# A change to a kernel

A Trainium2 kernel in Tile for eight cores. Each change is traced through the code before it is run; then its result is given, and at the end why.

## The inputs

From the reference program:

~~~python
D_MODEL = 2048
BATCH = 1
SEQ = 256
DEPTH = 1
GDN_HEADS = 8
GDN_DK = 128
GDN_DV = 128
GDN_CONV = 4
GDN_CHUNK = 64
FOX_HEADS = 8
FOX_DH = 128
FOX_BLOCK = 128
MEM_LEN = 256
MEM_HEADS = 4
MEM_DH = 256
D_FF = 4 * D_MODEL
N_BRANCH = 3
EPS = 1e-6
GDN_QK = GDN_HEADS * GDN_DK
GDN_V = GDN_HEADS * GDN_DV
GDN_QKV = 2 * GDN_QK + GDN_V
FOX_W = FOX_HEADS * FOX_DH
MEM_W = MEM_HEADS * MEM_DH
IN_SPLITS = (GDN_QKV, GDN_V, GDN_HEADS, GDN_HEADS, FOX_W, FOX_W, FOX_W, FOX_HEADS, MEM_W, N_BRANCH * D_MODEL)
D_IN = 2 * GDN_QK + 2 * GDN_V + 2 * GDN_HEADS + 3 * FOX_W + FOX_HEADS + MEM_W + N_BRANCH * D_MODEL
kernel_name = "hybrid_gdn_fox_memory_block"
_drawn_inputs = setup_float32
def setup_float32(seed: int = 0) -> dict:
    key = jax.random.key(0)
    ks = jax.random.split(key, 24)
    L, D = DEPTH, D_MODEL
    nrm = lambda k, shape, fan_in: jax.random.normal(k, shape, jnp.float32) * (fan_in ** -0.5)
    gain = lambda k, shape: 1.0 + 0.02 * jax.random.normal(k, shape, jnp.float32)
    a_log = jnp.log(jax.random.uniform(ks[5], (L, GDN_HEADS), jnp.float32, 1.0, 16.0))
    dt = jnp.exp(jax.random.uniform(ks[6], (L, GDN_HEADS), jnp.float32, np.log(1e-3), np.log(1e-1)))
    dt_bias = dt + jnp.log(-jnp.expm1(-dt))
    return {
        "x": jax.random.normal(ks[0], (BATCH, SEQ, D), jnp.float32),
        "mem": jax.random.normal(ks[1], (BATCH, MEM_LEN, D), jnp.float32),
        "g_mix": gain(ks[2], (L, D)),
        "w_in": nrm(ks[3], (L, D, D_IN), D),
        "conv_w": nrm(ks[4], (L, GDN_CONV, GDN_QKV), GDN_CONV),
        "a_log": a_log,
        "dt_bias": dt_bias,
        "gdn_norm_g": gain(ks[7], (L, GDN_DV)),
        "fox_b_f": jax.random.uniform(ks[8], (L, FOX_HEADS), jnp.float32, 1.0, 4.0),
        "fox_q_norm": gain(ks[9], (L, FOX_DH)),
        "fox_k_norm": gain(ks[10], (L, FOX_DH)),
        "g_mem": gain(ks[11], (L, D)),
        "w_mem_kv": nrm(ks[12], (L, D, 2 * MEM_W), D),
        "mem_q_norm": gain(ks[13], (L, MEM_DH)),
        "mem_k_norm": gain(ks[14], (L, MEM_DH)),
        "w_up_gdn": nrm(ks[15], (L, GDN_V, D), GDN_V),
        "w_up_fox": nrm(ks[16], (L, FOX_W, D), FOX_W),
        "w_up_mem": nrm(ks[17], (L, MEM_W, D), MEM_W),
        "w_out": nrm(ks[18], (L, D, D), D),
        "g_mlp": gain(ks[19], (L, D)),
        "w_ff1": nrm(ks[20], (L, D, D_FF), D),
        "w_ff2": nrm(ks[21], (L, D_FF, D), D_FF),
    }
def setup_float32(seed=0):
    import zlib
    import numpy as np
    out = dict(_drawn_inputs(seed))
    spreads = {}
    factors = {'g_mix': 4.197,
     'gdn_norm_g': 8.0,
     'fox_q_norm': 8.0,
     'fox_k_norm': 8.0,
     'g_mem': 8.0,
     'mem_q_norm': 8.0,
     'mem_k_norm': 8.0,
     'g_mlp': 3.354}
    for name, (base, spread) in spreads.items():
        noise = np.random.default_rng([zlib.crc32(name.encode()), seed]).standard_normal(out[name].shape)
        drawn = base * np.exp(spread * noise) if base else spread * noise
        out[name] = __import__('jax').numpy.asarray(drawn.astype(out[name].dtype))
    for name, factor in factors.items():
        out[name] = (out[name] * factor).astype(out[name].dtype)
    return out
def setup_inputs():
    return {k: jnp.asarray(v).astype(jnp.bfloat16) for k, v in setup_float32(0).items()}
~~~

## The kernel

This version passes the check below. Parts that the changes do not touch are left out, as marked.

~~~python
import numpy as np
import ml_dtypes
import concourse.bass as bass
from concourse import mybir
from concourse.replica_groups import get_hbm_peer
AF = mybir.ActivationFunctionType
ALU = mybir.AluOpType
AX = mybir.AxisListType
BF = mybir.dt.bfloat16
F32 = mybir.dt.float32
ALL = ("core_a", "core_b", "hbm")
EPS = 1e-6
def input_shard_spec():
    cols3 = (None, None, ALL)
    return {
        "g_mlp": (None, ALL),
        "a_log": (None, ALL), "dt_bias": (None, ALL), "fox_b_f": (None, ALL),
        "w_up_gdn": cols3, "w_up_fox": cols3, "w_up_mem": cols3,
        "w_out": cols3, "w_ff1": cols3,
        "w_ff2": (None, ALL, None),
    }
def _tables():
    i = np.arange(128)
    f = np.zeros((128, 4, 128), np.float32)
    f[:, 0] = np.eye(128)
    f[:, 1] = i[:, None] <= i[None, :]
    f[:, 2] = i[:, None] > i[None, :]
    f[:, 3] = np.where(i[None, :] <= i[:, None], 0.0, -1e30)
# ... lines 29 to 32 left out
    for l in range(7):
        w = 1 << l
        J, I = i[:, None], i[None, :]
        b[:, 3 + l] = (I // (2 * w) == J // (2 * w)) & ((I // w) % 2 == 1) & ((J // w) % 2 == 0)
    return f, b.astype(ml_dtypes.bfloat16)
def kernel(tc, ins, outs):
    nc = tc.nc
    V, S, G, T, D = nc.vector, nc.scalar, nc.gpsimd, nc.tensor, nc.sync
# ... lines 41 to 47 left out
    with tc.sbuf_pool(name="sb", bufs=1) as sb, tc.psum_pool(name="pb", bufs=3) as pb, \
            tc.psum_pool(name="pg", bufs=3) as pg, tc.psum_pool(name="po", bufs=2) as po:
        def st(shape, dt, name, **kw):
            return sb.tile(shape, dt, name=name, **kw)
        def big(name, shape=None, dt=F32):
            return pb.tile(shape or [128, 512], dt, name=name, tag="big")
        def chain(name, shape=None, dt=F32):
            return pg.tile(shape or [128, 512], dt, name=name, tag="chain")
        def small(name, shape=None, dt=F32):
            return po.tile(shape or [128, 512], dt, name=name, tag="small")
        loads = []
        def after(i, *prev):
            for p in prev:
                tc.add_manual_dep(i.ins, p.ins.name, dep_order, reason="order")
            return i
        win_n = [3]
        def row(*insts):
            for a, b in zip(insts, insts[1:]):
                after(b, a)
        def ld(out_, in_, hold=None):
            i = D.dma_start(out=out_, in_=in_).ins
            if hold is not None:
                tc.add_manual_dep(i, hold.ins.name, dep_sync, reason="hold")
            if loads:
                tc.add_manual_dep(i, loads[-1].name, dep_order, reason="load order")
            if len(loads) >= 5:
                tc.add_manual_dep(i, loads[-win_n[0]].name, dep_sync, reason="load window")
            loads.append(i)
        class Order:
            def __init__(self, eng):
                self.eng, self.last = eng, []
            def __getattr__(self, op):
                f = getattr(self.eng, op)
                def run(*a, **k):
                    i = after(f(*a, **k), *self.last)
                    self.last = [i]
                    return i
                return run
        pid = D.partition_id()
        par = pid % 2
        mine, theirs = par * 1024, 1024 - par * 1024
        hp = (pid // 2) * 256
        pidT = T.partition_id()
        own = (pidT % 2) * 128
        oth = 128 - own
        def rows_of(src, r0, n, c0, w):
            return src[bass.ds(r0, n), bass.ds(c0, w)].rearrange("(a p) f -> p a f", p=128)
        win, wkv = ins["w_in"][0], ins["w_mem_kv"][0]
        btab = st([128, 10, 128], BF, "btab")
        ftab = st([128, 4, 128], F32, "ftab")
        ident = btab[:, 0, :]
        rowx = st([16, 128], BF, "rowx")
        rowm = st([8, 128], BF, "rowm")
        rowb = st([9, 128], BF, "rowb")
        rowc = st([4, 3, 128], BF, "rowc")
        xt = [st([128, 2, 1024], BF, f"xt{i}", tag=f"xt{i}") for i in range(2)]
        Wqkv = st([128, 8, 3, 256], BF, "Wqkv", tag="wa")
        w24 = st([128, 8, 24], BF, "w24")
        pidg = G.partition_id()
        gmine = (pidg % 2) * 1024
        S.dma_start(out=btab[:, 0:1, :], in_=btab_d[:, 0:1, :])
        S.dma_start(out=rowx[:], in_=ins["g_mix"][0].rearrange("(a f) -> a f", f=128))
        S.preload_act_table_set("natural_log_exp_and_others")
        hb = st([128, 3], BF, "hb")
        for j, k in enumerate(("a_log", "dt_bias", "fox_b_f")):
            S.dma_start(out=hb[:, j:j + 1], in_=ins[k][:, :].to_broadcast([128, 1]))
        G.dma_start(out=rowm[:], in_=ins["g_mem"][0][bass.ds(gmine, 1024)].rearrange("(a f) -> a f", f=128))
        G.dma_start(out=rowc[:],
                    in_=ins["conv_w"][0].rearrange("k (s f) -> k s f", s=3)[:, :, bass.ds(pidg * 128, 128)])
        hot = st([128, 8], F32, "hot")
        G.dma_start(out=hot[:], in_=eye_d[bass.ds(pidg, 1), :].to_broadcast([128, 8]))
        G.dma_start(out=rowb[0:1, :], in_=ins["gdn_norm_g"][:, :])
        G.dma_start(out=rowb[1:2, :], in_=ins["fox_q_norm"][:, :])
        G.dma_start(out=rowb[2:3, :], in_=ins["fox_k_norm"][:, :])
        G.dma_start(out=rowb[3:5, :], in_=ins["mem_q_norm"][0].rearrange("(a f) -> a f", f=128))
        G.dma_start(out=rowb[5:7, :], in_=ins["mem_k_norm"][0].rearrange("(a f) -> a f", f=128))
        G.dma_start(out=rowb[7:9, :], in_=ins["g_mlp"][0].rearrange("(a f) -> a f", f=128))
        for tt in range(2):
            ld(xt[0][:, tt, :], ins["x"][0, tt * 128:tt * 128 + 128, bass.ds(mine, 1024)])
        for i in range(2):
            ld(Wqkv[:, 4 * i:4 * i + 4, 0, :], rows_of(win, mine + 512 * i, 512, hp + 1024, 256))
        for o, c0, n in ((0, 4096, 16), (16, 7184, 8)):
            D.dma_start(out=w24[:, :, o:o + n],
                        in_=win[bass.ds(mine, 1024), c0:c0 + n].rearrange("(a p) f -> p a f", p=128))
        ld(Wqkv[:, :, 1, :], rows_of(win, mine, 1024, hp, 256))
        ld(Wqkv[:, :, 2, :], rows_of(win, mine, 1024, hp + 2048, 256))
        ld(ftab[:], ftab_d[:, :, :])
        ld(btab[:, 1:, :], btab_d[:, 1:, :])
        win_n[0] = 2
        Wm = st([128, 8, 3, 256], BF, "Wm", tag="wm")
        ld(Wm[:, :, 0, :], rows_of(win, mine, 1024, hp + 7192, 256))
        mt = st([128, 2, 1024], BF, "mt", tag="mt")
        ld(mt[:], ins["mem"][0][:, bass.ds(mine, 1024)].rearrange("(t p) f -> p t f", p=128))
        ld(Wm[:, :, 1, :], rows_of(wkv, mine, 1024, hp, 256))
        ld(Wm[:, :, 2, :], rows_of(wkv, mine, 1024, hp + 1024, 256))
        Wz = st([128, 8, 4, 256], BF, "Wz", tag="wz")
        for j, c0 in ((2, 3072), (3, 6160), (0, 4112), (1, 5136)):
            ld(Wz[:, :, j, :], rows_of(win, mine, 1024, hp + c0, 256))
        for tt in range(2):
            ld(xt[1][:, tt, :], ins["x"][0, tt * 128:tt * 128 + 128, bass.ds(theirs, 1024)])
        xs = st([128, 2, 256], BF, "xs")
        D.dma_start(out=xs[:], in_=ins["x"][0][:, bass.ds(pid * 256, 256)].rearrange("(t p) f -> p t f", p=128))
        Wg = [None] * 3
        win_n[0] = 2
        for b in (2, 0, 1):
            Wg[b] = st([128, 16, 256], BF, f"Wg{b}", tag=f"f{b}")
            for i, r0 in enumerate((mine, theirs)):
                ld(Wg[b][:, 8 * i:8 * i + 8, :], rows_of(win, r0, 1024, pid * 256 + (8216 + 2048 * b), 256))
        def load_ff1(c, j, hold=None):
            ld(W1[j][:, c], ins["w_ff1"][0, 1024 * j:1024 * j + 1024, 256 * c:256 * c + 256].rearrange("(a p) f -> p a f", p=128),
               hold=hold)
        OT = [None] + [st([128, 8, 256], BF, f"OT{b}", tag=f"ot{b}") for b in (1, 2)]
        OA = [st([128, 8, 128], BF, f"OA{h}", tag=f"oa{h}") for h in range(2)]
        scR = st([128, 50], F32, "scR")
        kR = st([128, 256], BF, "kR")
        qvR = st([128, 2, 256], BF, "qvR")
        mR = st([128, 1024], F32, "mR", tag="mR")
        mvR = st([128, 258], F32, "mvR")
        YT = st([128, 2, 8, 256], BF, "YT")
        X2 = st([128, 2, 8, 256], BF, "X2")
        zvR = st([128, 2, 256], BF, "zvR")
        fR = st([128, 2, 256], F32, "fR", tag="fR")
        def collective(bufs, n):
            return tc.collective(replica_groups=[list(range(8))], shared_outs=[t[:] for t in bufs], sems=n)
        def gather(cc, sems, dst, src, a2a=False, pat=None):
            sem = sems.pop(0)
            if pat is None:
                pat = dict(rearrange="R p S f -> S p R f") if a2a else dict(repeat="R p f -> S p R f")
            inc = cc.remote_dma_broadcast_einops(dst, src, remote_sem=sem, **pat)
            cc.wait_inc(sem, inc, acquire=[dst])
        sent = []
        def swap(cc, sems, pairs, ns=2500):
            use = [sems.pop(0) for _ in pairs]
            for arm in tc.SwitchCoreId([mybir.EngineType.Pool], n=128):
                p = get_hbm_peer(arm.pa)
                for sem, (dst, src) in zip(use, pairs):
                    sent[:] = [cc.remote_dma(dst, src, remote_sem=sem, pid=p.peer_pid, routing_id=p.peer_routing_id,
                                             dma_engine_mask=p.peer_dma_mask)]
            for sem, (dst, _) in zip(use, pairs):
                cc.wait_inc(sem, bin(p.peer_dma_mask).count("1"), acquire=[dst], expected_ns=ns)
        with collective([OT[1], OT[2], *OA, scR, kR, qvR, mR, mvR, zvR, fR, YT, X2], 20) as cc:
            sems = list(cc.sems)
            ones = st([128, 128], BF, "ones")
            V.memset(ones[:], 1.0)
            onesf = st([128, 128], F32, "onesf")
            V.memset(onesf[:], 1.0)
            cst = st([128, 8], F32, "cst")
            V.memset(cst[:, 0:4], -0.5)
            V.memset(cst[:, 4:8], 0.5)
            pidv = V.partition_id()
            gpar, upper = (pidv % 2) * 8, pidv // 4
            gx = st([128, 24], F32, "gx")
            warm = st([128, 512], BF, "warm", tag="ctv")
# ... lines 201 to 204 left out
            def gcols(src, dst, name):
                n = src.shape[0]
                ps = small("gp" + name, [128, n], BF)
                T.transpose(ps[:], src[:], btab[:n, 0, :n])
                V.tensor_copy(dst, ps[:])
            ev = [None, None, None]
            seq = []
            def transposed(src, dst, g0, name, first=(), dfirst=(), pool=chain, VE=V, SE=S, on=None):
                for i in range(2):
                    ps = pool(f"tp{name}{i}", [128, 4, 256], BF)
                    for kb in range(4):
                        for tt in range(2):
                            c = (4 * i + kb) * 128
                            ev[2] = after(T.transpose(ps[:, kb, tt * 128:tt * 128 + 128], src[:, tt, c:c + 128], ident), *first)
                    d = dst[:, 4 * i:4 * i + 4, :]
                    g = gx[:, g0 + 4 * i:g0 + 4 * i + 4]
                    for kb in range(4):
                        if i == 0 and on is None:
                            ev[0] = after(VE.tensor_scalar(d[:, kb, :], ps[:, kb, :], g[:, kb:kb + 1], None, op0=ALU.mult), *dfirst)
                        else:
                            ev[1] = SE.activation(d[:, kb, :], ps[:, kb, :], AF.Copy, scale=g[:, kb:kb + 1])
            XT = st([128, 16, 256], BF, "XT", tag="xT")
            scS = st([128, 50], F32, "scS")
            junk = st([128, 1024], BF, "junk")
            for tt in range(2):
                S.activation(junk[:], xt[0][:, tt, :], AF.Square, accum_out=scS[:, 48 + tt:49 + tt])
            gxp = small("gxp", [128, 16], BF)
            T.transpose(gxp[:], rowx[:], btab[:16, 0, :16])
            VX, PX = Order(V), Order(T)
            for i in range(2):
                VX.tensor_copy(gx[:, 8 * i:8 * i + 8], gxp[:, bass.ds(gpar if i == 0 else 8 - gpar, 8)])
            xps = [chain(f"tpx0{i}", [128, n, 256], BF) for i, n in enumerate((4, 2, 2))]
            for tt in range(2):
                for c in range(8):
                    i, kb = (0, c) if c < 4 else (c // 2 - 1, c % 2)
                    PX.transpose(xps[i][:, kb, tt * 128:tt * 128 + 128], xt[0][:, tt, c * 128:c * 128 + 128], ident)
            for c in (4, 5, 0, 1, 2, 3, 6, 7):
                i, kb = (0, c) if c < 4 else (c // 2 - 1, c % 2)
# ... lines 243 to 247 left out
            def proj_t(j, off, ps):
                mms = [T.matmul(ps[:, :256], lhsT=Wqkv[:, kb, j, bass.ds(off, 128)], rhs=XT[:, kb, :],
                                start=kb == 0, stop=kb == 7) for kb in range(8)]
                if pj:
                    after(mms[0], *pj)
                pj[:] = [mms[-1]]
                return ps
            def add_t(ps, rec):
                return T.matmul(ps, lhsT=ident, rhs=rec, start=False, stop=True, skip_group_check=True)
# ... lines 257 to 259 left out
            for tt in range(2):
                for kb in range(8):
                    mm = T.matmul(sc[:, tt, :], lhsT=XT[:, kb, tt * 128:tt * 128 + 128], rhs=w24[:, kb, :],
                             start=kb == 0, stop=kb == 7)
                    after(mm, *pj)
            pj[:] = [mm]
            cw = small("cw", [128, 20], BF)
            for j in range(3):
                mm = T.transpose(cw[:, 4 * j:4 * j + 4], rowc[:, j, :], btab[:4, 0, :4])
                after(mm, *pj)
                pj[:] = [mm]
            mm = after(T.transpose(cw[:, 12:20], rowm[:], btab[:8, 0, :8]), *pj)
            pj[:] = [mm]
            VX.tensor_copy(scS[:, 0:48], sc[:].rearrange("p t c -> p (t c)"))
            swap(cc, sems, [(scR[:], scS[:])])
            cwf = st([128, 12], BF, "cwf")
            VX.tensor_copy(cwf[:], cw[:, 0:12])
# ... lines 277 to 279 left out
            VX.tensor_tensor(dw[:, 4 * j:4 * j + 4, :], btab[:, 0:1, :].to_broadcast([128, 4, 128]),
                                cwf[:, 4 * j:4 * j + 4].unsqueeze(2).to_broadcast([128, 4, 128]), op=ALU.mult)
            swap(cc, sems, [(kR[:], kS[:])])
            VX.tensor_copy(gx[:, 16:24], cw[:, 12:20])
            rst = st([128, 4], F32, "rst")
            V.tensor_tensor(rst[:, 0:2], scS[:, 48:50], scR[:, 48:50], op=ALU.add)
            V.tensor_scalar(rst[:, 0:2], rst[:, 0:2], 1.0 / 2048, EPS, op0=ALU.mult, op1=ALU.add)
            m2 = st([128, 4], F32, "m2")
            V.tensor_copy(m2[:, 0:2], rst[:, 0:2])
# ... lines 289 to 293 left out
            qvS = st([128, 2, 256], BF, "qvS")
            after(S.copy(qvS[:, 0, :], proj_t(1, oth, chain("qP"))[:, :256]), rexp)
            swap(cc, sems, [(qvR[:, 0, :], qvS[:, 0, :])])
            qps = proj_t(1, own, big("qps"))
            vcp = S.copy(qvS[:, 1, :], proj_t(2, oth, chain("vP"))[:, :256])
            rbp = small("rbp", [128, 256])
            for tt in range(2):
                mm = T.matmul(rbp[:, tt * 128:tt * 128 + 128], lhsT=rst[:, tt:tt + 1].to_broadcast([128, 128]),
                              rhs=ftab[:, 0, :], start=True, stop=True)
                after(mm, *pj)
                pj[:] = [mm]
            ak = after(add_t(kps[:, :256], kR[:]), mm)
            pj[:] = [ak]
            vps = proj_t(2, own, big("vps"))
            vpl = pj[0]
            swap(cc, sems, [(qvR[:, 1, :], qvS[:, 1, :])])
            for j in (2, 0):
                after(G.tensor_tensor(dw[:, 4 * j:4 * j + 4, :], btab[:, 0:1, :].to_broadcast([128, 4, 128]),
                                      cwf[:, 4 * j:4 * j + 4].unsqueeze(2).to_broadcast([128, 4, 128]), op=ALU.mult), *sent)
            def conv_in(ps, name):
                cp = st([128, 260], BF, "cp" + name)
                G.memset(cp[:, 0:3], 0.0)
                return cp, V.tensor_tensor(cp[:, 3:259], ps[:, :256], rbc[:], op=ALU.mult)
            def conv_mm(cp, j, name):
                c = (big if name == "v" else chain)("cv" + name)
                return c, [T.matmul(c[:, :256], lhsT=dw[:, 4 * j + i, :], rhs=cp[:, i:i + 256], start=i == 0, stop=i == 3)
                           for i in range(4)]
            def silu2(c, name):
                t = st([128, 256], F32, "ct" + name, tag="ct" + name)
                ta = S.activation(t[:], c[:, :256], AF.Tanh, scale=0.5)
                o = st([128, 256], BF, "cs" + name, tag="cs" + name)
                return o, ta, V.scalar_tensor_tensor(o[:], t[:], 1.0, c[:, :256], op0=ALU.add, op1=ALU.mult)
            rbc = st([128, 256], F32, "rbc")
            hbf = st([128, 3], F32, "hbf")
# ... lines 328 to 330 left out
            s24 = st([128, 2, 3, 8], F32, "s24")
            V.tensor_tensor(s24[:].rearrange("p t c h -> p (t c h)"), scS[:, 0:48], scR[:, 0:48], op=ALU.add)
            V.tensor_tensor(s24[:].rearrange("p t c h -> p (t c) h"), s24[:].rearrange("p t c h -> p (t c) h"),
                            hot[:].unsqueeze(1).to_broadcast([128, 6, 8]), op=ALU.mult)
            s6 = st([128, 2, 3], F32, "s6")
            V.tensor_reduce(s6[:].rearrange("p t c -> p (t c)"), s24[:].rearrange("p t c h -> p (t c) h"), axis=AX.X, op=ALU.add)
            sv = st([128, 2, 3], F32, "sv")
            V.tensor_tensor(sv[:], s6[:], rx.unsqueeze(2).to_broadcast([128, 2, 3]), op=ALU.mult)
            beta = st([128, 2], F32, "beta")
            sp = st([128, 2, 2], F32, "sp")
            V.tensor_scalar(sp[:, :, 0], sv[:, :, 1], hbf[:, 1:2], None, op0=ALU.add)
            V.tensor_scalar(sp[:, :, 1], sv[:, :, 2], hbf[:, 2:3], -1.0, op0=ALU.add, op1=ALU.mult)
            ab = st([128, 2, 2], F32, "ab")
            abi = V.scalar_tensor_tensor(ab[:], sp[:], -1.0, sp[:], op0=ALU.mult, op1=ALU.max)
            after(V.tensor_copy(rbc[:], rbp[:]), abi)
            ea = st([128, 1], F32, "ea")
            S.activation(ea[:], hbf[:, 0:1], AF.Exp)
            S.activation(ab[:], ab[:], AF.Exp, scale=-1.0)
            lnv = S.activation(ab[:], ab[:], AF.Ln, bias=1.0)
            after(vcp, lnv)
            V.scalar_tensor_tensor(sp[:], sp[:], 0.0, ab[:], op0=ALU.max, op1=ALU.add)
            gd = st([128, 2], F32, "gd")
            gdi = V.tensor_scalar(gd[:], sp[:, :, 0], ea[:], -1.0, op0=ALU.mult, op1=ALU.mult)
            spf = sp[:, :, 1]
            bt = after(S.activation(beta[:], sv[:, :, 0], AF.Tanh, scale=0.5), lnv)
            cpk, cpki = conv_in(kps, "k")
            cvk, ckm = conv_mm(cpk, 1, "k")
            row(vpl, ckm[0])
            Up = ftab[:, 1, :]
            gm = st([128, 2, 128], F32, "gm", tag="gm")
            gmi = [V.tensor_scalar(gm[:, tt, :], ftab[:, 2, :], gd[:, tt:tt + 1], None, op0=ALU.mult) for tt in range(2)]
            bti = V.tensor_scalar(beta[:], beta[:], 0.5, 0.5, op0=ALU.mult, op1=ALU.add)
            row(gdi, cpki, *gmi, bti)
            k2, tak, oki = silu2(cvk, "k")
            row(bt, tak)
            row(bti, oki)
            dp = small("dp", [128, 3, 128])
            dpm = [T.matmul(dp[:, 0, :], lhsT=gm[:, 0, :], rhs=Up, start=True, stop=True),
                   T.matmul(dp[:, 1, :], lhsT=gm[:, 1, :], rhs=Up, start=True, stop=True),
                   T.matmul(dp[:, 2, :], lhsT=gm[:, 0, :], rhs=onesf[:], start=True, stop=False),
                   T.matmul(dp[:, 2, :], lhsT=gd[:, 1:2].to_broadcast([128, 128]), rhs=Up, start=False, stop=True)]
            row(ckm[-1], *dpm)
            mvS = st([128, 258], F32, "mvS")
            nq = st([128, 4], F32, "nq")
            r2b = st([128, 2], F32, "r2b")
            eq = st([128, 2], F32, "eq")
            def products(idx, a):
                ps = chain(f"kk{idx}", [128, 3, 128])
                return ps, [T.matmul(ps[:, 0, :], lhsT=k2[:, 0:128], rhs=a[:, 0:128], start=True, stop=True),
                            T.matmul(ps[:, 1, :], lhsT=k2[:, 128:256], rhs=a[:, 128:256], start=True, stop=True),
                            T.matmul(ps[:, 2, :], lhsT=k2[:, 0:128], rhs=a[:, 128:256], start=True, stop=True)]
            def norms(idx, a):
                sq = st([128, 256], BF, f"sq{idx}", tag=f"sq{idx}")
                sqi = S.activation(sq[:], a[:], AF.Square)
                nqk = small(f"nqk{idx}", [128, 2])
                mm = [T.matmul(nqk[:, tt:tt + 1], lhsT=sq[:, tt * 128:tt * 128 + 128], rhs=ones[:, 0:1], start=True, stop=True)
                      for tt in range(2)]
                return sqi, mm, V.tensor_scalar(nq[:, idx:idx + 2], nqk[:], 4 * EPS, None, op0=ALU.add)
            aq = after(add_t(qps[:, :256], qvR[:, 0, :]), dpm[-1])
            cpq, cpqi = conv_in(qps, "q")
            row(oki, cpqi)
            kk, kkm = products(0, k2)
            sqk, nkm, nki = norms(0, k2)
            r2i = V.reciprocal(r2b[:], nq[:, 0:2])
            V.tensor_tensor(r2b[:], r2b[:], beta[:], op=ALU.mult)
            tpm = [chain(f"tpm{i}", [128, 4, 256], BF) for i in range(2)]
            tpt = [T.transpose(tpm[c // 4][:, c % 4, tt * 128:tt * 128 + 128], mt[:, tt, c * 128:c * 128 + 128], ident)
                   for c in range(8) for tt in range(2)]
            row(aq, *kkm, *nkm, *tpt)
            row(cpqi, nki, r2i)
            dte = st([128, 3, 128], F32, "dte")
            dtx = S.activation(dte[:], dp[:], AF.Exp)
            row(tak, sqk, dtx)
            dts = st([128, 2, 128], F32, "dts")
            dtsi = V.tensor_tensor(dts[:], dte[:, 0:2, :], btab[:, 1:2, :].to_broadcast([128, 2, 128]), op=ALU.mult)
            row(cpqi, dtsi)
            MT = st([128, 8, 256], BF, "MT", tag="MT")
            last = dtx
            for c in range(8):
                last = after(S.activation(MT[:, c, :], tpm[c // 4][:, c % 4, :], AF.Copy, scale=gx[:, 16 + c:17 + c]), last)
            seq[:] = [tpt[-1]]
            mS = st([128, 1024], F32, "mS", tag="xt0")
            def proj_n(act, rhs, n, tt, ps, chained=True, first=True):
                for kb in range(8):
                    mm = T.matmul(ps[:, :n], lhsT=act[:, kb, tt * 128:tt * 128 + 128], rhs=rhs(kb), start=kb == 0 and first, stop=kb == 7,
                                  skip_group_check=not first)
                    if kb == 0 and seq:
                        after(mm, seq[0])
                if chained:
                    seq[:] = [mm]
                return ps
            def mem_qk(w, act):
                ps = big(f"mqk{w}")
                for tt in range(2):
                    proj_n(act, lambda kb: Wm[:, kb, w, :], 256, tt, ps[:, tt * 256:tt * 256 + 256])
                    if w == tt == 0:
                        seq[:] = [after(add_t(vps[:, :256], qvR[:, 1, :]), *seq)]
                return ps
            def mem_out(w, ps, *prev):
                d = mS[:, 512 * w:512 * w + 512]
                after(S.copy(d[:, 0:256], ps[:, 0:256]), *prev)
                after(V.tensor_copy(d[:, 256:512], ps[:, 256:512]), *prev)
            mq0 = mem_qk(0, XT)
            CT = [st([128, 128], BF, f"CT{tt}") for tt in range(2)]
            for tt in range(2):
                cti = V.scalar_tensor_tensor(CT[tt][:], kk[:, tt, :], r2b[:, tt:tt + 1], dts[:, tt, :], op0=ALU.mult, op1=ALU.mult)
            BT = st([128, 128], BF, "BT")
            V.scalar_tensor_tensor(BT[:], kk[:, 2, :], r2b[:, 0:1], dte[:, 2, :], op0=ALU.mult, op1=ALU.mult)
            Cm = [[None, None] for _ in range(7)]
            for l in range(7):
                for tt in range(2):
                    m = st([128, 128], BF, f"Cm{l}{tt}")
                    mi = (V if l < 1 else G).tensor_tensor(m[:], CT[tt][:], btab[:, 3 + l, :], op=ALU.mult)
                    if l >= 1:
                        after(mi, *sent)
                    Cm[l][tt] = m
            TA = [None, None]
# ... lines 448 to 455 left out
            for l in range(1, 7):
                for tt in range(2):
# ... lines 458 to 460 left out
                    U = st([128, 128], BF, f"U{l}{tt}", tag=f"U{tt}", bufs=2)
# ... lines 462 to 481 left out
            Z = st([128, 2, 128], BF, "Z")
# ... lines 483 to 497 left out
            PT = st([128, 3, 128], BF, "PT")
# ... lines 499 to 532 left out
            def pe(i):
                after(i, *seq)
                seq[:] = [i]
            def TM(*a, **k):
                pe(T.matmul(*a, **k))
            def TT(*a):
                pe(T.transpose(*a))
            def pool(i):
                after(i, *sent)
                sent[:] = [i]
            VV, SS = Order(V), Order(S)
# ... lines 544 to 569 left out
            for js, ps in ((0, fO), (2, zO)):
                for tt in range(2):
                    proj_n(XT, lambda kb: Wz[:, kb, js:js + 2, bass.ds(own, 128)], 256, tt, ps[:, tt * 256:tt * 256 + 256], first=tt == 0)
            def exps(lgs, mxs, name):
                out_ = []
                for i, (lg, mx) in enumerate(zip(lgs, mxs)):
                    e = st([128, lg.shape[-1]], F32, f"e{name}{i}", tag=f"e{name}{i}")
                    sm = st([128, 1], F32, f"sm{name}{i}")
                    SS.activation(e[:], lg, AF.Exp, bias=mx, accum_out=sm[:])
                    out_.append((e, sm))
                return out_
            def finish(xs_, name):
                out_ = []
                for i, (e, sm) in enumerate(xs_):
                    VV.reciprocal(sm[:], sm[:])
                    p = st([128, e.shape[-1]], BF, f"p{name}{i}")
                    SS.activation(p[:], e[:], AF.Copy, scale=sm[:])
                    out_.append(p)
                return out_
            gt, gps = {}, {}
            def gate(b, cb, lo=0, hi=16):
                if lo == 0:
                    gps[b, cb] = big(f"g{b}{cb}")
                for kb in range(lo, hi):
                    TM(gps[b, cb][:, :256], lhsT=Wg[b][:, kb, cb * 128:cb * 128 + 128], rhs=XT[:, kb, :], start=kb == 0, stop=kb == 15)
            def gate_out(b, cb):
                p = st([128, 256], F32, f"gp{b}{cb}", tag=("ctk", "ctq")[cb])
                VV.tensor_tensor(p[:], gps[b, cb][:, :256], rbc[:], op=ALU.mult)
                t = st([128, 256], BF, f"gt{b}{cb}")
                SS.activation(t[:], p[:], AF.Tanh, scale=0.5)
                gt[b, cb] = t
# ... lines 601 to 603 left out
            def delta_stats():
                oa = chain("oa", [128, 2, 128])
                TM(oa[:, 0, :], lhsT=PT[:, 0, :], rhs=Z[:, 0, :], start=True, stop=True)
                TM(oa[:, 1, :], lhsT=PT[:, 2, :], rhs=Z[:, 0, :], start=True, stop=False)
                TM(oa[:, 1, :], lhsT=PT[:, 1, :], rhs=Z[:, 1, :], start=False, stop=True)
                for tt in range(2):
                    oas.append(oa[:, tt, :])
                    SS.activation(junk[:, :128], oa[:, tt, :], AF.Square, accum_out=ost[:, tt:tt + 1])
                VV.scalar_tensor_tensor(ost[:], ost[:], 1.0 / 128, eq[:], op0=ALU.mult, op1=ALU.add)
                pool(G.tensor_tensor(orr[:], ost[:], cst[:, 0:2], op=ALU.pow))
            fst = st([128, 2, 2], F32, "fst")
            fraw = []
            jund2 = st([128, 128], BF, "jund2")
            for tt in range(2):
                f = st([128, 256], F32, f"fqk{tt}")
                VV.tensor_tensor(f[:], fO[:, tt * 256:tt * 256 + 256], fR[:, tt, :], op=ALU.add)
                fraw.append(f)
                for j in range(2):
                    fj, a = f[:, 128 * j:128 * j + 128], fst[:, tt, j:j + 1]
                    if j:
                        VV.scalar_tensor_tensor(jund2[:], fj, 1.0, fj, op0=ALU.mult, op1=ALU.mult, accum_out=a)
                    else:
                        SS.activation(junk[:, :128], fj, AF.Square, accum_out=a)
            fr = st([128, 2, 2], F32, "fr")
            VV.scalar_tensor_tensor(fr[:], fst[:], 1.0 / 128, em[:, 0:2].unsqueeze(2).to_broadcast([128, 2, 2]),
                                    op0=ALU.mult, op1=ALU.add)
            pool(G.tensor_tensor(fr[:].rearrange("p a b -> p (a b)"), fr[:].rearrange("p a b -> p (a b)"), cst[:, 0:4], op=ALU.pow))
            transposed(xt[1], XT[:, 8:16, :], 8, "x1", seq, pool=big, VE=VV, SE=SS)
            seq[:] = [ev[2]]
            mT = []
# ... lines 634 to 645 left out
            for tt in range(2):
                pe(add_t(zO[:, tt * 256:tt * 256 + 256], zvR[:, tt, :]))
            delta_stats()
            pool(G.tensor_tensor(rm, m2[:, 2:4], cst[:, 0:2], op=ALU.pow))
            gate(2, 0)
            fns = []
# ... lines 652 to 698 left out
            for tt in range(2):
                lg = st([128, 128 * (tt + 1)], F32, f"lg{tt}")
                VV.tensor_tensor(lg[:], lps[tt], fb[:, tt:2 * tt + 1, :].rearrange("p a f -> p (a f)"), op=ALU.add)
                VV.tensor_reduce(mxf[:, tt:tt + 1], lg[:], axis=AX.X, op=ALU.max, negate=True)
                lgs.append(lg[:])
# ... lines 704 to 712 left out
            va = st([128, 256], F32, "va", tag="gm")
            pool(G.tensor_tensor(va[:], mvo[:], mvR[:, 0:256], op=ALU.add))
            for tt in range(2):
                v = st([128, 128], BF, f"Vm{tt}")
                pool(G.tensor_scalar(v[:], va[:, tt * 128:tt * 128 + 128], rm[:, tt:tt + 1], None, op0=ALU.mult))
                Vm.append(v)
            otp = chain("otp", [128, 2, 128], BF)
# ... lines 720 to 729 left out
            for tt in range(2):
                oaT = st([128, 128], BF, f"oaT{tt}")
                SS.activation(oaT[:], otp[:, tt, :], AF.Copy, scale=gc[:, 0:1])
                gather(cc, sems, OA[tt][:], oaT[:])
            gate(0, 1, 0, 4)
            mo = small("mo", [128, 256])
            for kt in range(2):
                TM(mo[:], lhsT=Vm[kt][:], rhs=mPT[:, kt, :], start=kt == 0, stop=kt == 1)
            omT = st([128, 256], BF, "omT")
            SS.copy(omT[:], mo[:])
            gather(cc, sems, OT[2][:], omT[:])
            gate_out(2, 1)
            gate(0, 1, 4, 8)
            gate(0, 1, 8, 16)
            ptp = small("ptp", [128, 3, 128], BF)
            for tt in range(2):
                for kt in range(tt + 1):
                    TT(ptp[:, tt + kt, :], fps[tt][:, kt * 128:kt * 128 + 128], ident)
            fPT = st([128, 3, 128], BF, "fPT")
            VV.tensor_copy(fPT[:], ptp[:])
            gate_out(0, 0)
            gate(1, 0, 0, 8)
            fo = small("fo", [128, 256])
            TM(fo[:, 0:128], lhsT=Vf[0][:], rhs=fPT[:, 0, :], start=True, stop=True)
            TM(fo[:, 128:256], lhsT=Vf[0][:], rhs=fPT[:, 1, :], start=True, stop=False)
            TM(fo[:, 128:256], lhsT=Vf[1][:], rhs=fPT[:, 2, :], start=False, stop=True)
            obT = st([128, 256], BF, "obT", tag="obT")
            SS.copy(obT[:], fo[:])
            obi = SS.last[0]
            gather(cc, sems, OT[1][:], obT[:])
            gate_out(0, 1)
            gate(1, 0, 8, 16)
# ... lines 762 to 767 left out
            for b, k in ((2, "w_up_mem"), (0, "w_up_gdn"), (1, "w_up_fox")):
                ld(Wu[b], ins[k][0].rearrange("(a p) f -> p a f", p=128))
            Wo = st([128, 16, 256], BF, "Wo", tag="wo")
            for i in range(2):
                ld(Wo[:, 8 * i:8 * i + 8, :], ins["w_out"][0, 1024 * i:1024 * i + 1024, :].rearrange("(a p) f -> p a f", p=128))
            W1 = [st([128, 4, 8, 256], BF, f"W1{j}", tag=("wa", "wz")[j]) for j in range(2)]
            for c in range(2):
# ... lines 775 to 782 left out
            def up(b, h, ps, cbs):
                hs = slice(h * 128, h * 128 + 128)
                for cb in cbs:
                    for k in range(8):
                        TT2.matmul(ps[:, cb * 128:cb * 128 + 128], lhsT=Wu[b][:, k, cb * 128:cb * 128 + 128],
                                   rhs=OT[b][:, k, hs] if b else OA[h][:, k, :], start=k == 0, stop=k == 7)
            def gated(b, h, ps, cb):
                V.scalar_tensor_tensor((acc if b == 2 else tmp)[h][:, cb, :], gt[b, cb][:, h * 128:h * 128 + 128], 1.0,
                                       ps[:, cb * 128:cb * 128 + 128], op0=ALU.add, op1=ALU.mult)
            yb = [st([128, 2, 128], BF, f"yb{h}", tag=("csk", "csq")[h]) for h in range(2)]
            ups = {}
            for b in (2, 0, 1):
# ... lines 795 to 799 left out
                for cb in range(2):
                    gated(b, 0, ps, cb)
                    if b != 2:
                        ybi = V.tensor_tensor((yb if b else acc)[0][:, cb, :], acc[0][:, cb, :], tmp[0][:, cb, :], op=ALU.add)
                    if b == 1:
                        gather(cc, sems, YT[:, 0, :, cb * 128:cb * 128 + 128], yb[0][:, cb, :])
            for b in (0, 1):
                ups[b] = (chain if b else big)(f"u{b}1")
            for cb in range(2):
                for b in (2, 0, 1):
                    if cb or b != 2:
                        up(b, 1, ups[b], (cb,))
                    gated(b, 1, ups[b], cb)
                    if b != 2:
                        ybi = V.tensor_tensor((yb if b else acc)[1][:, cb, :], acc[1][:, cb, :], tmp[1][:, cb, :], op=ALU.add)
                    if b == cb == 0:
                        load_ff1(2, 0, ybi)
                gather(cc, sems, YT[:, 1, :, cb * 128:cb * 128 + 128], yb[1][:, cb, :])
            xraw = st([128, 2, 256], BF, "xraw")
            xps = small("xrp", [128, 2, 256], BF)
            for kb in range(2):
                for tt in range(2):
                    TT2.transpose(xps[:, kb, tt * 128:tt * 128 + 128], xs[:, tt, kb * 128:kb * 128 + 128], ident)
            SS.copy(xraw[:], xps[:])
            x2 = st([128, 2, 2, 128], F32, "x2", tag="mt")
            sqp = small("sqp", [128, 2])
            hhs = [st([128, 2, 128], BF, f"hh{h}", tag=("sq0", "sq2")[h]) for h in range(2)]
            s2 = [st([128, 2, 128], BF, f"s2{h}", tag=("kS", "obT")[h]) for h in range(2)]
            even, odd = range(0, 16, 2), range(1, 16, 2)
            def w_out(h, ps, cb, kbs):
                for kb in kbs:
                    TT2.matmul(ps[:, 0:128], lhsT=Wo[:, kb, cb * 128:cb * 128 + 128],
                               rhs=YT[:, h, kb // 2, (kb % 2) * 128:(kb % 2) * 128 + 128], start=kb == 0, stop=kb == 15)
            def x2_out(h, ps, cb):
                V.scalar_tensor_tensor(x2[:, h, cb, :], ps[:, 0:128], 0.5, xraw[:, cb, h * 128:h * 128 + 128],
                                       op0=ALU.mult, op1=ALU.add)
                i = V.tensor_scalar(hhs[h][:, cb, :], x2[:, h, cb, :], gc[:, 7 + cb:8 + cb], None, op0=ALU.mult)
                S.activation(s2[h][:, cb, :], x2[:, h, cb, :], AF.Square)
                return i
# ... lines 839 to 841 left out
            for cb in range(2):
                w_out(0, wps[cb], cb, odd)
                hhi = x2_out(0, wps[cb], cb)
                gather(cc, sems, X2[:, 0, :, cb * 128:cb * 128 + 128], hhs[0][:, cb, :])
            win_n[0] = 5
            for c, j in ((2, 1), (3, 0), (3, 1)):
# ... lines 848 to 852 left out
            for cb in range(2):
                hhi = x2_out(1, wps[cb], cb)
            gather(cc, sems, X2[:, 1], hhs[1][:].rearrange("p a f -> p (a f)"))
            W2 = []
            win_n[0] = 3
            for j in range(4):
                t = st([128, 2, 2048], BF, f"W2{j}", tag=("f1", "f2", "f0", "wm")[j])
                for i in range(2):
                    ld(t[:, i, :], ins["w_ff2"][0, 256 * j + 128 * i:256 * j + 128 * i + 128, :], hold=hhi)
                W2.append(t)
            HT = [st([128, 8, 128], BF, f"HT{h}", tag=f"oa{h}") for h in range(2)]
            def ff1(h, hbk, ps, kbs):
                o = (hbk // 2) * 128
                for kb in kbs:
                    TT2.matmul(ps[:, o:o + 128], lhsT=W1[kb // 8][:, hbk // 2, kb % 8, (hbk % 2) * 128:(hbk % 2) * 128 + 128],
                               rhs=X2[:, h, kb // 2, (kb % 2) * 128:(kb % 2) * 128 + 128], start=kb == 0, stop=kb == 15)
            def ff1_out(h, q, ps):
                r = st([128, 512], F32, f"rl{h}{q}", tag=("xt0", "mR")[q])
                S.activation(r[:], ps[:], AF.Relu)
                V.tensor_tensor(HT[h][:].rearrange("p (a t) f -> p t a f", t=2)[:, q], r[:].rearrange("p (a f) -> p a f", f=128),
                                r[:].rearrange("p (a f) -> p a f", f=128), op=ALU.mult)
# ... lines 874 to 887 left out
        PR = st([128, 4096], BF, "PR", tag="wo")
        FO = [st([128, n, 8, 64], BF, f"FO{i}", tag=t) for i, (t, n) in enumerate((("ot1", 2), ("MT", 2), ("ot2", 2), ("fR", 1), ("zvR", 1)))]
        XR = st([128, 8, 128], F32, "XR", tag="xT")
        with collective([SQr, PR, XR, *FO], 13) as cc:
# ... lines 892 to 902 left out
            XS = st([128, 8, 128], F32, "XS", tag="xt1")
# ... lines 904 to 917 left out
            VO = Order(V)
# ... lines 919 to 928 left out
                def mms(q, js):
                    i, lo, hi = cuts[q]
                    o = 8 * c + 512 * i
                    for j in js:
                        TT2.matmul(ps[q][:, 64 * lo:64 * hi], lhsT=HT[h][:, j, :], rhs=W2[j // 2][:, j % 2, o + 64 * lo:o + 64 * hi],
                                   start=j == 0, stop=j == 7)
# ... lines 935 to 940 left out
            def exchange(n):
                gather(cc, sems, parts[n], pbs[n][:], a2a=True)
            def reduce(n):
                h, c, w = groups[n]
                src = st([128, w], F32, f"sm{n}", tag="sm", bufs=2)
                if n < 4:
                    VO.tensor_reduce(src[:], parts[n].rearrange("p r f -> p f r"), axis=AX.X, op=ALU.add)
                else:
                    src = small(f"sr{n}", [128, w])
                    for r in range(8):
                        TT2.matmul(src[:], lhsT=ident, rhs=parts[n][:, r, :], start=r == 0, stop=r == 7)
                VO.scalar_tensor_tensor(fin[h][:, c:c + w], src[:], rr2[:, h:h + 1], x2n[:, h, c:c + w],
                                        op0=ALU.mult, op1=ALU.add)
            spans = [(0, 0, 128), (0, 128, 128), (1, 0, 128), (1, 128, 64), (1, 192, 64)]
            def store(k):
                h, lo, w = spans[k]
                gather(cc, sems, FO[k][:], fin[h][:, lo:lo + w].rearrange("p (c f) -> p c f", f=64),
                       pat=dict(repeat="R p c f -> S p c R f"))
                D.dma_start(out=orows[h, :, 8 * lo:8 * lo + 8 * w], in_=FO[k][:].rearrange("p c r f -> p (c r f)"))
# ... lines 960 to 983 left out
~~~

## The check

Each version is built for the chip and then run in the instruction-level simulator with its race detector on. The run must end, and the outputs must be finite and agree with the reference within bounds. A version can fail by a data race, a semaphore race, a deadlock, NaN or inf, wrong values, a read of memory that it has not written, or a refusal by the build. The simulator fills memory that was never written with NaN and refuses most reads of bytes that still belong to an earlier tile. Tile gives a tile its slot at its first write; tiles of one tag take their slots in the order in which the code first writes them, while other ready work may be reordered; a deadlock over slots is found when the kernel is built.

## Change 1, to the kernel above

~~~diff
--- before.py
+++ after.py
@@ -13,6 +13,7 @@
 def input_shard_spec():
     cols3 = (None, None, ALL)
     return {
+        "x": (None, None, "hbm"), "mem": (None, None, "hbm"), "g_mem": (None, "hbm"),
         "g_mlp": (None, ALL),
         "a_log": (None, ALL), "dt_bias": (None, ALL), "fox_b_f": (None, ALL),
         "w_up_gdn": cols3, "w_up_fox": cols3, "w_up_mem": cols3,
@@ -83,6 +84,9 @@
                     self.last = [i]
                     return i
                 return run
+        xt = [st([128, 2, 1024], BF, f"xt{i}", tag=f"xt{i}") for i in range(2)]
+        for tt in range(2):
+            ld(xt[0][:, tt, :], ins["x"][0, tt * 128:tt * 128 + 128, :])
         pid = D.partition_id()
         par = pid % 2
         mine, theirs = par * 1024, 1024 - par * 1024
@@ -100,18 +104,16 @@
         rowm = st([8, 128], BF, "rowm")
         rowb = st([9, 128], BF, "rowb")
         rowc = st([4, 3, 128], BF, "rowc")
-        xt = [st([128, 2, 1024], BF, f"xt{i}", tag=f"xt{i}") for i in range(2)]
         Wqkv = st([128, 8, 3, 256], BF, "Wqkv", tag="wa")
         w24 = st([128, 8, 24], BF, "w24")
         pidg = G.partition_id()
-        gmine = (pidg % 2) * 1024
         S.dma_start(out=btab[:, 0:1, :], in_=btab_d[:, 0:1, :])
         S.dma_start(out=rowx[:], in_=ins["g_mix"][0].rearrange("(a f) -> a f", f=128))
         S.preload_act_table_set("natural_log_exp_and_others")
         hb = st([128, 3], BF, "hb")
         for j, k in enumerate(("a_log", "dt_bias", "fox_b_f")):
             S.dma_start(out=hb[:, j:j + 1], in_=ins[k][:, :].to_broadcast([128, 1]))
-        G.dma_start(out=rowm[:], in_=ins["g_mem"][0][bass.ds(gmine, 1024)].rearrange("(a f) -> a f", f=128))
+        G.dma_start(out=rowm[:], in_=ins["g_mem"][0].rearrange("(a f) -> a f", f=128))
         G.dma_start(out=rowc[:],
                     in_=ins["conv_w"][0].rearrange("k (s f) -> k s f", s=3)[:, :, bass.ds(pidg * 128, 128)])
         hot = st([128, 8], F32, "hot")
@@ -122,8 +124,6 @@
         G.dma_start(out=rowb[3:5, :], in_=ins["mem_q_norm"][0].rearrange("(a f) -> a f", f=128))
         G.dma_start(out=rowb[5:7, :], in_=ins["mem_k_norm"][0].rearrange("(a f) -> a f", f=128))
         G.dma_start(out=rowb[7:9, :], in_=ins["g_mlp"][0].rearrange("(a f) -> a f", f=128))
-        for tt in range(2):
-            ld(xt[0][:, tt, :], ins["x"][0, tt * 128:tt * 128 + 128, bass.ds(mine, 1024)])
         for i in range(2):
             ld(Wqkv[:, 4 * i:4 * i + 4, 0, :], rows_of(win, mine + 512 * i, 512, hp + 1024, 256))
         for o, c0, n in ((0, 4096, 16), (16, 7184, 8)):
@@ -135,18 +135,15 @@
         ld(btab[:, 1:, :], btab_d[:, 1:, :])
         win_n[0] = 2
         Wm = st([128, 8, 3, 256], BF, "Wm", tag="wm")
+        mt = st([128, 2, 1024], BF, "mt", tag="mt")
+        ld(mt[:], ins["mem"][0].rearrange("(t p) f -> p t f", p=128))
         ld(Wm[:, :, 0, :], rows_of(win, mine, 1024, hp + 7192, 256))
-        mt = st([128, 2, 1024], BF, "mt", tag="mt")
-        ld(mt[:], ins["mem"][0][:, bass.ds(mine, 1024)].rearrange("(t p) f -> p t f", p=128))
         ld(Wm[:, :, 1, :], rows_of(wkv, mine, 1024, hp, 256))
         ld(Wm[:, :, 2, :], rows_of(wkv, mine, 1024, hp + 1024, 256))
         Wz = st([128, 8, 4, 256], BF, "Wz", tag="wz")
         for j, c0 in ((2, 3072), (3, 6160), (0, 4112), (1, 5136)):
             ld(Wz[:, :, j, :], rows_of(win, mine, 1024, hp + c0, 256))
-        for tt in range(2):
-            ld(xt[1][:, tt, :], ins["x"][0, tt * 128:tt * 128 + 128, bass.ds(theirs, 1024)])
         xs = st([128, 2, 256], BF, "xs")
-        D.dma_start(out=xs[:], in_=ins["x"][0][:, bass.ds(pid * 256, 256)].rearrange("(t p) f -> p t f", p=128))
         Wg = [None] * 3
         win_n[0] = 2
         for b in (2, 0, 1):
@@ -185,7 +182,7 @@
                                              dma_engine_mask=p.peer_dma_mask)]
             for sem, (dst, _) in zip(use, pairs):
                 cc.wait_inc(sem, bin(p.peer_dma_mask).count("1"), acquire=[dst], expected_ns=ns)
-        with collective([OT[1], OT[2], *OA, scR, kR, qvR, mR, mvR, zvR, fR, YT, X2], 20) as cc:
+        with collective([OT[1], OT[2], *OA, scR, kR, qvR, mR, mvR, zvR, fR, YT, X2, xt[1]], 21) as cc:
             sems = list(cc.sems)
             ones = st([128, 128], BF, "ones")
             V.memset(ones[:], 1.0)
@@ -307,9 +304,17 @@
             vps = proj_t(2, own, big("vps"))
             vpl = pj[0]
             swap(cc, sems, [(qvR[:, 1, :], qvS[:, 1, :])])
+            swap(cc, sems, [(xt[1][:], xt[0][:])])
             for j in (2, 0):
                 after(G.tensor_tensor(dw[:, 4 * j:4 * j + 4, :], btab[:, 0:1, :].to_broadcast([128, 4, 128]),
                                       cwf[:, 4 * j:4 * j + 4].unsqueeze(2).to_broadcast([128, 4, 128]), op=ALU.mult), *sent)
+            xoff = (pidg % 4) * 256
+            half = st([128, 2], F32, "half")
+            after(G.tensor_tensor(half[:, 0:1], hot[:, 0:1], hot[:, 2:3], op=ALU.add), *sent)
+            G.tensor_tensor(half[:, 1:2], hot[:, 5:6], hot[:, 7:8], op=ALU.add)
+            G.tensor_tensor(half[:, 0:1], half[:, 0:1], half[:, 1:2], op=ALU.add)
+            G.tensor_scalar(half[:, 1:2], half[:, 0:1], -1.0, 1.0, op0=ALU.mult, op1=ALU.add)
+            G.tensor_scalar(xs[:], xt[0][:, :, bass.ds(xoff, 256)], half[:, 0:1], None, op0=ALU.mult)
             def conv_in(ps, name):
                 cp = st([128, 260], BF, "cp" + name)
                 G.memset(cp[:, 0:3], 0.0)
@@ -396,7 +401,7 @@
             tpm = [chain(f"tpm{i}", [128, 4, 256], BF) for i in range(2)]
             tpt = [T.transpose(tpm[c // 4][:, c % 4, tt * 128:tt * 128 + 128], mt[:, tt, c * 128:c * 128 + 128], ident)
                    for c in range(8) for tt in range(2)]
-            row(aq, *kkm, *nkm, *tpt)
+            row(aq, *kkm, *tpt[:3], *nkm, *tpt[3:])
             row(cpqi, nki, r2i)
             dte = st([128, 3, 128], F32, "dte")
             dtx = S.activation(dte[:], dp[:], AF.Exp)
@@ -615,7 +620,7 @@
             fraw = []
             jund2 = st([128, 128], BF, "jund2")
             for tt in range(2):
-                f = st([128, 256], F32, f"fqk{tt}")
+                f = st([128, 256], F32, f"fqk{tt}", tag=f"fqk{tt}")
                 VV.tensor_tensor(f[:], fO[:, tt * 256:tt * 256 + 256], fR[:, tt, :], op=ALU.add)
                 fraw.append(f)
                 for j in range(2):
@@ -741,6 +746,9 @@
             gate_out(2, 1)
             gate(0, 1, 4, 8)
             gate(0, 1, 8, 16)
+            xq = st([128, 2, 256], BF, "xq", tag="fqk1")
+            pool(G.tensor_scalar(xq[:], xt[1][:, :, bass.ds(xoff, 256)], half[:, 1:2], None, op0=ALU.mult))
+            pool(G.tensor_tensor(xs[:], xs[:], xq[:], op=ALU.add))
             ptp = small("ptp", [128, 3, 128], BF)
             for tt in range(2):
                 for kt in range(tt + 1):
@@ -812,7 +820,7 @@
                     gated(b, 1, ups[b], cb)
                     if b != 2:
                         ybi = V.tensor_tensor((yb if b else acc)[1][:, cb, :], acc[1][:, cb, :], tmp[1][:, cb, :], op=ALU.add)
-                    if b == cb == 0:
+                    if (b, cb) == (1, 0):
                         load_ff1(2, 0, ybi)
                 gather(cc, sems, YT[:, 1, :, cb * 128:cb * 128 + 128], yb[1][:, cb, :])
             xraw = st([128, 2, 256], BF, "xraw")
~~~

### Trace

1. Hunks in order.
 - (a) `input_shard_spec`: `x`, `mem` and `g_mem` become split by "hbm", so each core holds 1024 of the 2048 columns.
 - (b) `xt` and its two `ld` calls move above `D.partition_id()` and lose `bass.ds(mine, 1024)`.
 - (c) `gmine` goes; `rowm` reads the whole local `g_mem`.
 - (d) `mt` loads before `Wm[:, :, 0, :]`; the loads of `xt[1]` and `xs` go.
 - (e) `xt[1]` joins the shared buffers; semaphores go 20 to 21.
 - (f) New swap of `xt[0]` into `xt[1]`; new `xoff` and `half`; GpSimd writes `xs`.
 - (g) `row(aq, ...)` places three transposes before `nkm`.
 - (h) `fqk{tt}` gets a tag.
 - (i) `xq` on tag "fqk1", then an add into `xs`.
 - (j) `load_ff1(2, 0, ybi)` moves from b=0 to b=1 at cb=0.

2. Shards. Is the local half the one formerly called `mine`? Old offset: `par * 1024` with `par = pid % 2`. In `ALL = ("core_a", "core_b", "hbm")` the last axis varies fastest. The kernel pairs ALL-sharded `w_up_*` columns with gate columns at `pid * 256`, so the linear index is pid and hbm is pid % 2. Core 5 had columns 1024..2047 and still has them. `rows_of(win, mine, ...)` uses unsharded `w_in` with the same half, so contraction rows match. The gain `rowx` is still whole and is picked by `gpar`. `rowm` is [8,128] = 1024 values, the shard's size. The shapes `[128, 1024]` for each `xt[0][:, tt, :]` and `[128, 2, 1024]` for `mt` match too.

3. Moved loads. `ld` needs `loads`, `win_n` and `D`; all are printed above the new place. `dep_order` and `dep_sync` are not printed as defined, but no printed line between the old and new place defines them, so they lie in the omitted lines 41 to 47, above. The order remains x0, x1, Wqkv twice. The fifth load is the first to use `loads[-3]`. Removing two loads of `xt[1]` only shortens the list; every `loads[-n]` still names an earlier load. No load waits for a later one.

4. Every removed writer needs a replacement. `xt[1]`: formerly two loads, now `swap(cc, sems, [(xt[1][:], xt[0][:])])`, whose `cc.wait_inc(..., acquire=[dst])` precedes both readers in code: `transposed(xt[1], XT[:, 8:16, :], 8, ...)` and the later `xq`. The peer's half is the old `theirs`, and `gx[:, 8:16]` comes from `8 - gpar`, the same half. `xs`: formerly a DMA, now GpSimd; its readers are `TT2.transpose(... xs[:, tt, ...])`, after both new writes in code.

5. Selection for `xs`. Wanted columns: pid*256..pid*256+255, inside half pid // 4 at offset (pid % 4)*256 = `xoff`. Locally held half: pid % 2. They agree for pid 0 (0,0), 2 (0,0), 5 (1,1), 7 (1,1); they disagree for 1, 3, 4, 6. `half[:, 0:1]` sums `hot` columns 0, 2, 5, 7, which is 1 exactly there. `half[:, 1:2]` becomes 1 minus that. Core 0: `xs` = 1·xt[0][0:256], `xq` = 0·xt[1]. Core 4: `xs` = 0·xt[0], `xq` = 1·xt[1][0:256], where its peer 5 holds half 1, global column 1024 = 4·256. Core 7: offset 768 in xt[0], global 1792. Multiplication by 1 and addition of 0 are exact in bf16, and inputs are finite, so no NaN comes from 0·x.

6. Are the new GpSimd instructions legal? All operands are SBUF tiles: `hot`, `half`, `xt`, `xs`, `xq`. The Trainium skill's GPSIMD page bars PSUM. `[P,1]` fp32 scalars with a bf16 result already appear in `Vm`'s `G.tensor_scalar(... rm[:, tt:tt + 1] ...)`. The dynamic offset uses `pidg`, GpSimd's own register, and 768 + 256 = 1024 stays within the row. Within `half`, the in-place sum reads column 1 before the last instruction overwrites it; dependencies are tracked by Tile, and each core touches only its own partitions. Only the first is put behind `sent`; the second may go earlier, since it needs `hot` alone and writes another column.

7. Semaphore count. `swap` pops one semaphore per pair. One pair is added and the request grows by one, so the count follows whatever the omitted calls use. Within this collective the new semaphore is not shared with another transfer, so no increment of a different transfer in it can meet its wait.

8. Slot of `xt[0]`: `mS` has tag "xt0". Its first write (`mem_out`) now also waits for the remote read of `xt[0]` and for GpSimd's `xs`. Can these wait on `mS`? The swap needs `xt[0]` loaded and the peer in the same place; `half` needs `hot` and `*sent`, the swap just issued. Neither needs `mS`. The swap of `mS` into `mR` comes later. GpSimd's `Cm` products need `CT`, built before any `mem_out` result is needed. No cycle shows.

9. Slot of `xt[1]`: `XS` on "xt1" belongs to the second collective, after `xq`, the last reader. Size: 2·1024·2 = 4096 bytes against 8·128·4 = 4096. Can the peer write into `xt[1]` while something else is there? It is the tag's first tile, with no earlier local write. It also stands in `shared_outs`, as `mR` does, whose tag is likewise reused by a later local tile.

10. PE order. `tpt[:3]` are (c0,t0), (c0,t1), (c1,t0), all in `tpm[0]`. Chain has three slots, first written as kk0, tpm0, tpm1 in both versions. Does freeing tpm0's slot need `nkm`? The earlier chain tiles are read by `vcp` (after `lnv`), the `qvS` copy and `silu2`; `nkm` waits for `sqk`, after `tak`. None of these depends on `nkm`. `tpt[0]` also needs the `mt` load, whose predecessors are loads only. `nkm` writes `nqk` on tag "small", a separate pool, so it shares no bank with `tpm0`. Each transpose is issued once, and `seq[:] = [tpt[-1]]` still names the last.

11. Tag "fqk1": `f` is 256·4 = 1024 bytes and `xq` 2·256·2 = 1024. `xq` waits for the last reader of `fraw[1]`. Those readers are in omitted lines, but `fraw` holds the raw q and k, and `lps` made from them is consumed at `lg`, printed before `xq`. `pool` chains `xq` behind `va` and `Vm`, and the `fr` pow that those readers need is earlier in that chain. No circular wait appears. Net space: `half`, tiny.

12. `load_ff1` hold. At cb=0 the order b = 2, 0, 1 hits (1, 0) once; `ybi` is then the V add into `yb[1][:, 0, :]`. It needs `Wu`, `OT` and `gt`, all from earlier loads or gathers, not `W1`. The load is issued later only; loads after it in the list follow in order, and ff1 reads come later still.

13. Weighing. No fault was followed to a failure. The riskiest new access is the peer's write into `xt[1]` with its two readers, closed by `cc.wait_inc(..., acquire=[dst])` and by `xt[1]` in `shared_outs`. What remains is unseen: the omitted readers of `fraw[1]` and other uses of removed names. The forecast is that the version should pass.

Verdict before the run: it passes the check (chance of passing: 86 in 100).

### Result

The version passed the check.

## Why change 1 passed

A near version was refused by the build:

~~~text
ValueError: Not enough space for pool "sb" with 208.28125 kb per partition, max_allocated=0 in MemoryType.SB. There was 207.8740234375 kb per partition left
Pool allocated at kernel.py:49
~~~

From that version to this one:

~~~diff
--- before.py
+++ after.py
@@ -311,5 +311,4 @@
             xoff = (pidg % 4) * 256
             half = st([128, 2], F32, "half")
-            xq = st([128, 2, 256], BF, "xq", tag="omT2")
             after(G.tensor_tensor(half[:, 0:1], hot[:, 0:1], hot[:, 2:3], op=ALU.add), *sent)
             G.tensor_tensor(half[:, 1:2], hot[:, 5:6], hot[:, 7:8], op=ALU.add)
@@ -622,5 +621,5 @@
             jund2 = st([128, 128], BF, "jund2")
             for tt in range(2):
-                f = st([128, 256], F32, f"fqk{tt}")
+                f = st([128, 256], F32, f"fqk{tt}", tag=f"fqk{tt}")
                 VV.tensor_tensor(f[:], fO[:, tt * 256:tt * 256 + 256], fR[:, tt, :], op=ALU.add)
                 fraw.append(f)
@@ -748,4 +747,5 @@
             gate(0, 1, 4, 8)
             gate(0, 1, 8, 16)
+            xq = st([128, 2, 256], BF, "xq", tag="fqk1")
             pool(G.tensor_scalar(xq[:], xt[1][:, :, bass.ds(xoff, 256)], half[:, 1:2], None, op0=ALU.mult))
             pool(G.tensor_tensor(xs[:], xs[:], xq[:], op=ALU.add))
~~~

The tightest place is the SBUF budget of pool "sb". Besides `half`, of 8 bytes, the change needs one scratch tile, `xq`, of 2·256·2 = 1024 bytes per partition. By the rule of Tile, tiles of one tag share their slots and a new tag adds its own.

In the near version `xq` carried `tag="omT2"`, a tag no printed line of the kernel uses. The two versions differ in space by this tile's tag alone, and the other one was built, so "omT2" cost the pool at least the bytes that were missing. The message gives 208.28125 kb wanted against 207.8740234375 kb left, 417 bytes too many.

In this version `f` gets `tag=f"fqk{tt}"` and `xq` gets `tag="fqk1"`. `f` is 256·4 = 1024 bytes, so `xq` fits the slot without enlarging it. If "omT2" held nothing else, taking 1024 bytes off the refused sum leaves 207.28125 kb, about 607 bytes under the limit. That sum is derived, not printed by a run.

With one slot to the tag (`bufs=1`), as here, sharing works only if the tile written first has readers that do not wait on the second. `f` is written at `VV.tensor_tensor(f[:], fO...`. The `xq` line now stands after `gate(0, 1, 8, 16)`, far below. Tile orders `xq`'s write behind the last reader of that `f`, whose lines are partly left out; the pass shows no deadlock there.

On a chip. No chip run of this version is shown, and a pass in the simulator leaves that open.

The trace in hindsight. The forecast was right. Step 11 decided it: it found both tiles to be 1024 bytes in one slot and the only net growth to be `half`; it did not form the pool's total, which the left-out lines do not allow.

Step 3 is false in "The fifth load is the first to use `loads[-3]`": the test `len(loads) >= 5` runs before the append, so the sixth load is the first. Step 12 is false in saying that `gt` comes from "earlier loads or gathers": `gate_out` writes it with `SS.activation` from the gate products. Those do not read `W1` either, so its conclusion stands.

Step 2 rested on an inferred axis order, and step 11 on omitted readers of `fraw[1]`; the pass settles both for the simulator. It also settles the doubt about removed names in left-out lines.

To carry over. When an added scratch tile enters an SBUF pool that is nearly full, check whether its tag adds a slot or reuses one of at least its size, and that the shared tag's earlier tile is written before it and has readers that do not wait on the new tile.
